# A change to a kernel

A Trainium2 kernel in Tile for eight cores. Each change is traced through the code before it is run; then its result is given, and at the end why.

## The inputs

From the reference program:

~~~python
D_MODEL = 1024
BATCH = 1
SEQ = 256
DEPTH = 2
HEAD_DIM = 64
A_HEADS = 8
A_KV = 2
B_HEADS = 8
B_KV = 2
C_HEADS = 4
C_KV = 2
C_V_DIM = 2 * HEAD_DIM
WINDOW = 128
BLOCK = 128
GRID_W = 64
ROPE_THETA = 10000.0
NUM_BUCKETS = 32
MAX_DISTANCE = 128
N_BIAS_HEADS = B_HEADS + C_HEADS
D_FF = 2816
N_BRANCH = 3
BRANCH_WIDTH = 512
EPS = 1e-6
A_Q_W = A_HEADS * HEAD_DIM
A_KV_W = A_KV * HEAD_DIM
B_Q_W = B_HEADS * HEAD_DIM
B_KV_W = B_KV * HEAD_DIM
C_Q_W = C_HEADS * 2 * HEAD_DIM
C_K_W = C_KV * 2 * HEAD_DIM
C_V_W = C_KV * C_V_DIM
IN_SIZES = (A_Q_W, A_KV_W, A_KV_W, B_Q_W, B_KV_W, B_KV_W, C_Q_W, C_K_W, C_V_W, N_BRANCH * D_MODEL)
IN_COLS = sum(IN_SIZES)
kernel_name = "hybrid_gated_axial_window_diff_attn_encoder"
_drawn_inputs = setup_float32
def setup_float32(seed: int = 0) -> dict:
    key = jax.random.key(0)
    ks = jax.random.split(key, 24)
    f32 = jnp.float32
    nrm = lambda k, shape, sc: jax.random.normal(k, shape, f32) * sc
    gain = lambda k, shape: 1.0 + 0.02 * jax.random.normal(k, shape, f32)
    return {
        "x": jax.random.normal(ks[0], (BATCH, SEQ, D_MODEL), f32),
        "rel_bias": nrm(ks[1], (NUM_BUCKETS, N_BIAS_HEADS), 0.5),
        "norm_ffn1": gain(ks[2], (DEPTH, D_MODEL)),
        "w_ffn1_in": nrm(ks[3], (DEPTH, D_MODEL, 2 * D_FF), D_MODEL ** -0.5),
        "w_ffn1_out": nrm(ks[4], (DEPTH, D_FF, D_MODEL), D_FF ** -0.5),
        "norm_mix": gain(ks[5], (DEPTH, D_MODEL)),
        "w_in": nrm(ks[6], (DEPTH, D_MODEL, IN_COLS), D_MODEL ** -0.5),
        "qnorm_a": gain(ks[7], (DEPTH, HEAD_DIM)),
        "knorm_a": gain(ks[8], (DEPTH, HEAD_DIM)),
        "sink_b": nrm(ks[9], (DEPTH, B_HEADS), 0.5),
        "lam_q1": nrm(ks[10], (DEPTH, HEAD_DIM), 0.1),
        "lam_k1": nrm(ks[11], (DEPTH, HEAD_DIM), 0.1),
        "lam_q2": nrm(ks[12], (DEPTH, HEAD_DIM), 0.1),
        "lam_k2": nrm(ks[13], (DEPTH, HEAD_DIM), 0.1),
        "subln_c": gain(ks[14], (DEPTH, C_V_DIM)),
        "w_branch": nrm(ks[15], (DEPTH, N_BRANCH, BRANCH_WIDTH, D_MODEL), BRANCH_WIDTH ** -0.5),
        "w_out": nrm(ks[16], (DEPTH, D_MODEL, D_MODEL), D_MODEL ** -0.5),
        "norm_ffn2": gain(ks[17], (DEPTH, D_MODEL)),
        "w_ffn2_in": nrm(ks[18], (DEPTH, D_MODEL, 2 * D_FF), D_MODEL ** -0.5),
        "w_ffn2_out": nrm(ks[19], (DEPTH, D_FF, D_MODEL), D_FF ** -0.5),
        "norm_final": gain(ks[20], (D_MODEL,)),
    }
def setup_float32(seed=0):
    import zlib
    import numpy as np
    out = dict(_drawn_inputs(seed))
    spreads = {}
    factors = {'norm_ffn1': 4.113,
     'norm_mix': 2.676,
     'qnorm_a': 8.0,
     'knorm_a': 8.0,
     'sink_b': 64.0,
     'lam_k1': 2.851,
     'subln_c': 5.198,
     'norm_ffn2': 5.449,
     'norm_final': 8.796}
    for name, (base, spread) in spreads.items():
        noise = np.random.default_rng([zlib.crc32(name.encode()), seed]).standard_normal(out[name].shape)
        drawn = base * np.exp(spread * noise) if base else spread * noise
        out[name] = __import__('jax').numpy.asarray(drawn.astype(out[name].dtype))
    for name, factor in factors.items():
        out[name] = (out[name] * factor).astype(out[name].dtype)
    return out
def setup_inputs():
    return {k: jnp.asarray(v).astype(jnp.bfloat16) for k, v in setup_float32(0).items()}
~~~

## The kernel

This version passes the check below. Parts that the changes do not touch are left out, as marked.

~~~python
import math
import ml_dtypes
import numpy as np
import concourse.bass as bass
import concourse.tile as tile
from concourse import mybir
BF = mybir.dt.bfloat16
F32 = mybir.dt.float32
FH = mybir.dt.float16
ALU = mybir.AluOpType
ACTF = mybir.ActivationFunctionType
AX = mybir.AxisListType
# ... lines 13 to 38 left out
def _tables():
    bf = ml_dtypes.bfloat16
    rel = np.arange(-255, 256)
    oh = np.zeros((33, 1024), np.float32)
# ... lines 43 to 56 left out
    cs = np.stack([cos, sin], 0).reshape(2, 2, 128, 64).transpose(2, 0, 1, 3)
# ... lines 58 to 63 left out
def kernel(tc: tile.TileContext, ins: dict, outs: list) -> None:
    nc = tc.nc
    out = outs[0]
    pid = nc.partition_id()
    kvg = pid // 4
    head_c = pid // 2
# ... lines 70 to 73 left out
    d_idf = nc.inline_tensor(t_idf, name="c_idf")
    d_oh = nc.inline_tensor(t_oh, name="c_oh")
    d_cs = nc.inline_tensor(t_cs, name="c_cs")
# ... lines 77 to 84 left out
    ):
        def bank(name):
            return pp.tile([128, 512], F32, name=name, tag="bank")
        def bankb(name, dt=FH):
            return pp.tile([128, 1024], dt, name=name, tag="bank")
        class Queue:
# ... lines 91 to 93 left out
            def add(self, key, o, i):
                self.todo.append((key, o, i))
            def issue(self, n=1000, pace=2, after=None):
                dep = lambda d, on: tc.add_manual_dep(
                    d.ins, on.ins.name,
                    mybir.DependencyInfo(mybir.DependencyClass.Sync, mybir.DependencyReason.DATA), reason="pace")
                for _ in range(min(n, len(self.todo))):
                    _k, o, i = self.todo.pop(0)
                    d = nc.sync.dma_start(out=o, in_=i)
                    if after is not None:
                        dep(d, after)
                        after = None
                    self.done.append(d)
                    if pace and len(self.done) > pace:
                        dep(d, self.done[-1 - pace])
            def flush(self, key):
                last = max([j for j, t in enumerate(self.todo) if t[0] == key], default=-1)
                self.issue(last + 1)
        Q = Queue()
        lastpe = [None]
        def mm(*a, **k):
            lastpe[0] = nc.tensor.matmul(*a, **k)
# ... lines 116 to 125 stand in the diff
        idh = cp.tile([128, 128], FH, name="idh")
        idf = cp.tile([128, 128], F32, name="idf")
        g1 = cp.tile([128, 8], BF, name="g1")
        tabb = cp.tile([33, 2], BF, name="tabb")
        oh = cp.tile([33, 1024], BF, name="oh")
        nc.vector.memset(tabb[32:33, :], 1.0)
        nc.sync.dma_start(out=x_tok[:, 0, :], in_=xv[0])
        nc.sync.dma_start(out=idb[:], in_=d_idb[:])
        nc.sync.dma_start(out=g1[:], in_=ins["norm_ffn1"][0].rearrange("(p k) -> p k", k=8))
        nc.gpsimd.tensor_copy(idh[:], idb[:])
# ... lines 136 to 147 left out
        def load_mix(l):
            wq[l] = wm.tile([128, 8, 256], BF, name=f"wq{l}", tag="wq")
            wkv[l] = wm.tile([128, 8, 128], BF, name=f"wkv{l}", tag="wkv")
            wg[l] = wm.tile([128, 8, 384], BF, name=f"wg{l}", tag="wg")
            wbr[l] = wm.tile([128, 3, 4, 128], BF, name=f"wbr{l}", tag="wbr")
            wmx[l] = wm.tile([128, 8, 128], BF, name=f"wmx{l}", tag="wmx")
            src = ins["w_in"][l].rearrange("(k p) c -> p k c", p=128)
            u = pid // 2
            g = pid % 2
            c_ab = 512 + pid * 64 + (pid // 4) * 512
            c_c = 2048 + u * 64 + g * 128 + (pid // 4) * 128
            Q.add(f"wkv{l}", wkv[l][:, :, 0:64], src[:, :, bass.ds(c_ab, 64)])
            Q.add(f"wkv{l}", wkv[l][:, :, 64:128], src[:, :, bass.ds(c_c, 64)])
            Q.add(f"wq{l}", wq[l][:, :, 0:64], src[:, :, bass.ds(pid * 64, 64)])
            Q.add(f"wq{l}", wq[l][:, :, 64:128], src[:, :, bass.ds(1536 + head_c * 128, 64)])
            Q.add(f"wq{l}", wq[l][:, :, 128:192], src[:, :, bass.ds(768 + pid * 64, 64)])
            Q.add(f"wq{l}", wq[l][:, :, 192:256], src[:, :, bass.ds(1600 + head_c * 128, 64)])
            for n in range(3):
                for k in range(0, 8, 4):
                    Q.add(f"wg{l}", wg[l][:, k:k + 4, n * 128:(n + 1) * 128],
                         src[:, k:k + 4, bass.ds(GATE0 + n * 1024 + pid * 128, 128)])
            for n in range(2):
                Q.add(f"wbr{l}", wbr[l][:, n], ins["w_branch"][l, n].rearrange("(p q) c -> p q c", q=4))
            Q.add(f"wbr{l}", wbr[l][:, 2], ins["w_branch"][l, 2].rearrange("(j p) c -> p j c", p=128))
            Q.add(f"wmx{l}", wmx[l][:], ins["w_out"][l].rearrange("(p q) c -> p q c", q=8))
# ... lines 173 to 188 stand in the diff
        nc.vector.memset(mhalf[:], -0.5)
        def rpow(o, i, n):
# ... lines 191 to 195 left out
        xT, R = [None, None], [None, None]
        gcf = cp.tile([128, 6], F32, name="gcf")
        gcc = cp.tile([128, 6], F32, name="gcc")
        xo, xg = [None, None], [None, None]
        def start(h):
            xt = sp.tile([128, 8, 128], FH, name=f"xt0{h}", tag=f"xt0{h}", bufs=1)
            src = x_tok[:, h, :].rearrange("p (c k) -> p c k", k=8)
            for a in range(2):
                pt = bankb("pt", BF)
# ... lines 205 to 216 left out
        def own_slice():
            for i, c in enumerate((0, 2, 5, 1, 3)):
                nc.vector.tensor_copy(gcf[:, i:i + 1], gcb[:, c:c + 1])
            for i, c in enumerate([1.0, 0.5, 1.0, 1.0, 0.5]):
                nc.vector.tensor_scalar(out=gcc[:, i:i + 1], in0=gcf[:, i:i + 1], scalar1=c, scalar2=None, op0=ALU.mult)
            for h in range(2):
                xg[h] = sp.tile([128, 128], F32, name=f"xg{h}", tag=f"xg{h}", bufs=2)
                nc.gpsimd.tensor_scalar(out=xg[h][:], in0=xo[h][:], scalar1=gcf[:, 0:1], scalar2=None, op0=ALU.mult)
        def own_x():
            pt = bankb("pto", BF)
            for h in range(2):
                xc = sp.tile([128, 128], BF, name="xc", tag="xc")
                nc.vector.tensor_copy(xc[:], x_tok[:, h, bass.ds(pid * 128, 128)])
                nc.tensor.transpose(pt[:, h * 128:(h + 1) * 128], xc[:], idb[:])
# ... lines 231 to 242 stand in the diff
        snk8 = cp.tile([128, 2], F32, name="snk8")
# ... lines 244 to 258 stand in the diff
                nc.sync.dma_start(out=biasB[:, n, :], in_=scratch[0, o:o + 128 * 511].rearrange("(p f) -> p f", f=511)[:, 0:256])
            nc.sync.dma_start(out=biasC[:], in_=scratch[1, bass.ds(255 - qb * 128, 128 * 511)].rearrange("(p f) -> p f", f=511)[:, 0:256])
        def gain_tables(l):
            for u in range(2):
                g = qkg[:, u, l, :]
                nc.vector.tensor_tensor(out=gcs[:, u, l, 0], in0=cs[:, 0], in1=g.unsqueeze(1).to_broadcast([128, 2, 64]), op=ALU.mult)
                for t in range(2):
                    w = lambda v: v.rearrange("p h (e s i) -> p h e s i", s=2, i=16)[:, :, :, t, :]
# ... lines 267 to 274 stand in the diff
                out=lp[:].rearrange("p i l d -> p (i l d)"),
                in0=lmb[:, 0:2, :].rearrange("p i d -> p (i d)"),
                in1=lmb[:, 2:4, :].rearrange("p i d -> p (i d)"), op=ALU.mult)
            ls = sp.tile([128, 2, 2], F32, name="ls", tag="ls", bufs=1)
            nc.vector.tensor_reduce(out=ls[:], in_=lp[:], axis=AX.X, op=ALU.add)
            le = sp.tile([128, 2, 2], F32, name="le", tag="le", bufs=1)
            nc.scalar.activation(le[:].rearrange("p i l -> p (i l)"), ls[:].rearrange("p i l -> p (i l)"), ACTF.Exp)
            nc.vector.tensor_tensor(out=nlam[:], in0=le[:, 1, :], in1=le[:, 0, :], op=ALU.subtract)
            for l in range(2):
                li = 0.8 - 0.6 * math.exp(-0.3 * l)
                nc.vector.tensor_scalar(out=nlam[:, l:l + 1], in0=nlam[:, l:l + 1], scalar1=-li, scalar2=None, op0=ALU.add)
                nc.vector.tensor_scalar(out=slf[:, l:l + 1], in0=slb[:, l:l + 1], scalar1=1.0 - li, scalar2=None, op0=ALU.mult)
            nc.vector.tensor_copy(snk[:], snkb[:])
            nc.vector.tensor_scalar(out=snk8[:], in0=snkb[:], scalar1=8.0, scalar2=None, op0=ALU.mult)
# ... lines 289 to 291 left out
        rX = [[rt(f"rX{i}{h}", [128, 8, 128]) for h in range(2)] for i in range(2)]
        rS = [[rt(f"rS{i}{h}", [128, 8, 1], F32) for h in range(2)] for i in range(6)]
        rK = [[rt(f"rK{i}{h}", [128, 8, 128]) for h in range(2)] for i in range(2)]
        rYA = [rt("rYA", [128, 4, 256])] * 2
# ... lines 296 to 300 left out
        for grp in (rH, rX, rS, rK):
            for a in grp:
                every += [t[:] for t in a]
        every += [rYA[0][:], rYB[0][:], rYC[0][:]]
# ... lines 305 to 323 stand in the diff
                s = next(sems)
                inc = cc.remote_dma_broadcast_einops(dst, src, remote_sem=s, **kw)
                cc.wait_inc(s, inc, acquire=[dst])
            def gather(dst, src):
                send(dst, src, repeat="R p f -> S p R f")
            def post(h, ps, c, ni, rx, rs):
                four = ni != 0 and ni != 3
                xs = sp.tile([128, 128], FH, name="xs", tag=f"xp{h}")
                nc.vector.scalar_tensor_tensor(xs[:], ps, gcc[:, ni:ni + 1], xg[h][:], op0=ALU.mult, op1=ALU.add)
                gather(rx[h][:], xs[:])
# ... lines 334 to 350 stand in the diff
                    R[h] = new_r(st[:], h, f"p{ni}{h}")
                takes[h] = take
                sums_[h] = sums
# ... lines 354 to 365 stand in the diff
                    Q.flush(f"wi{self.f}")
                    self.pa[h] = bank("pa")
                    for k in range(8):
                        mm(self.pa[h][:, 0:256], xT[h][:, k, :], self.view(k, 0, 8), start=k == 0, stop=k == 7)
                def in_b(self, h):
                    self.pb[h] = bank("pb")
                    o = self.pb[h][:, 0:448].rearrange("p (s c) -> p s c", s=2)
# ... lines 373 to 407 stand in the diff
                    if a == 0:
                        self.ps = bank("po")
                        if self.finish is final:
                            nc.tensor.matmul(self.ps[:, 0:128], xo[h][:], idf[:], start=True, stop=False)
                    ps = self.ps
                    for j in range(a, b):
                        if self.finish is final:
                            mm(ps[:, 0:128], rH[0][h][:, j, :], w[:, j, :], start=False, stop=j == 21)
                        else:
                            mm(ps[:, 0:128], w[:, j, :], rH[0][h][:, j, :], start=j == 0, stop=j == 21)
                    if b == 22:
                        self.finish(h, ps[:, 0:128])
                def in_all(self):
                    for h in range(2):
                        self.pa[h] = bank("pa")
                        self.pb[h] = bank("pb")
                    for k in range(8):
                        for h in range(2):
                            o = self.pb[h][:, 0:448].rearrange("p (s c) -> p s c", s=2)
                            mm(self.pa[h][:, 0:256], xT[h][:, k, :], self.view(k, 0, 8), start=k == 0, stop=k == 7)
# ... lines 428 to 462 stand in the diff
                    self.actv(0, 1)
                    self.in_a(1)
                    burst(self.bursts[1])
                    takes[1]()
                    self.tr(0, 1)
                    self.actv(1, 0)
# ... lines 469 to 476 stand in the diff
                        self.out(1, 0, 22)
# ... lines 478 to 483 stand in the diff
            def normrope(u, l, h, src, dst, nm):
                sc = sp.tile([128, 1], F32, name="sc" + nm, tag=f"sc{nm}{h}")
                jk = sp.tile([128, 64], BF, name="jk" + nm, tag="jk" + nm)
                nc.scalar.activation(jk[:], src, ACTF.Square, scale=0.125, accum_out=sc[:])
                a = sp.tile([128, 64], F32, name="ra" + nm, tag="ra" + nm)
                nc.vector.tensor_tensor(out=a[:], in0=src, in1=gcs[:, u, l, 0, h], op=ALU.mult)
                b = sp.tile([128, 64], F32, name="rb" + nm, tag="rb" + nm)
                v = lambda t: t.rearrange("p (e s i) -> p e s i", s=2, i=16)
                for t in range(2):
                    nc.vector.tensor_tensor(out=v(b[:])[:, :, t, :], in0=v(src)[:, :, 1 - t, :], in1=v(gcs[:, u, l, 1, h])[:, :, t, :], op=ALU.mult)
                nc.vector.tensor_scalar(out=sc[:], in0=sc[:], scalar1=EPS, scalar2=None, op0=ALU.add)
# ... lines 495 to 498 left out
            def mixer(l, finish, bursts):
                Wq, Wk, Wg, Wb, Wm = wq[l], wkv[l], wg[l], wbr[l], wmx[l]
# ... lines 501 to 503 left out
                tg = [sp.tile([128, 384], F32, name="tg", tag=f"tg{h}", bufs=1) for h in range(2)]
# ... lines 505 to 508 left out
                kTa = sp.tile([64, 256], FH, name="kTa", tag="kTa")
                ka = sp.tile([128, 2, 64], FH, name="ka", tag="ka")
# ... lines 511 to 515 left out
                def kvproj(h):
                    Q.flush(f"wkv{l}")
                    pk = bank("pk")
                    for k in range(8):
                        mm(pk[:, 0:128], xT[h][:, k, :], Wk[:, k, :], start=k == 0, stop=k == 7)
                    kvs = sp.tile([128, 128], FH, name="kvs", tag=f"kvs{h}")
                    nc.scalar.copy(kvs[:], pk[:, 0:128])
                    gather(rK[l][h][:], kvs[:])
                def qproj(h):
                    Q.flush(f"wq{l}")
                    pq = bank("pq")
                    for k in range(8):
                        mm(pq[:, 0:256], xT[h][:, k, :], Wq[:, k, :], start=k == 0, stop=k == 7)
                    return pq
# ... lines 530 to 543 stand in the diff
                def ktrans(h):
                    pkT = bankb("pkT")
                    for u in range(3):
                        nc.tensor.transpose(pkT[:, u * 128:(u + 1) * 128], kv[h][:, u, :], idh[:])
                    nc.vector.tensor_copy(kTc[64:128, :, h * 128:(h + 1) * 128], pkT[64:128, 0:256].rearrange("p (m t) -> p m t", m=2))
                    nc.scalar.copy(kTb[:, h * 128:(h + 1) * 128], pkT[0:64, 256:384])
                def rowmax(u, n):
                    nc.vector.tensor_reduce(out=mx[u][:, n:n + 1], in_=S[u][:, n * 256:(n + 1) * 256], axis=AX.X, op=ALU.max)
                def negmax(u):
                    if u == "B":
                        nc.vector.tensor_scalar(out=mx[u][:], in0=mx[u][:], scalar1=snk8[:, l:l + 1], scalar2=-0.125, op0=ALU.max, op1=ALU.mult)
# ... lines 555 to 564 left out
                def scale_tr(u):
# ... lines 566 to 568 left out
                    for n in range(2):
                        for kb in range(2):
                            nc.tensor.transpose(ppt[:, kb * 256 + n * 128:kb * 256 + (n + 1) * 128], P[u][:, n, kb * 128:(kb + 1) * 128], idh[:])
                    PT = sp.tile([128, 2, 256], FH, name="PT", tag="PT" + u, bufs=1)
# ... lines 573 to 575 left out
                def pv(u, PT, v, dst):
                    py = bank("py")
                    for kb in range(2):
                        nc.tensor.matmul(py[0:64, 0:256], kv[kb][:, v, 0:64], PT[:, kb, :], start=kb == 0, stop=kb == 1)
                    ys = sp.tile([64, 256], FH, name="ys", tag="ys" + u)
# ... lines 581 to 605 stand in the diff
                pqT = bankb("pqT")
                for h in range(2):
                    for m in range(2):
# ... lines 609 to 617 stand in the diff
                for m in range(2):
                    o = S["C"][:, m * 256:(m + 1) * 256]
                    nc.tensor.matmul(o, idb[:], biasC[:], start=True, stop=False)
                    nc.tensor.matmul(o, qTc[64:128, m, :], kTc[64:128, m, :], start=False, stop=True)
                for n in range(2):
# ... lines 623 to 649 stand in the diff
                dg = sp.tile([128, 2, 128], FH, name="dg", tag="dg")
                nc.vector.tensor_scalar(out=dg[:, 0, :], in0=idh[:], scalar1=rs["C"][:, 0:1], scalar2=None, op0=ALU.mult)
                nc.vector.tensor_scalar(out=dg[:, 1, :], in0=idh[:], scalar1=lr[:], scalar2=None, op0=ALU.mult)
                pct = bank("pct")
                for kb in range(2):
                    for m in range(2):
                        nc.tensor.matmul(pct[:, kb * 128:(kb + 1) * 128], P["C"][:, m, kb * 128:(kb + 1) * 128], dg[:, m, :], start=m == 0, stop=m == 1)
# ... lines 657 to 662 stand in the diff
                expo("A", 0)
                po = bank("poc")
                for kb in range(2):
                    nc.tensor.matmul(po[:, 0:128], cT[:, kb, :], kv[kb][:, 2:4, 64:128], start=kb == 0, stop=kb == 1)
                so = sp.tile([128, 1], F32, name="so", tag="so")
# ... lines 668 to 676 stand in the diff
                pv("B", PTB, 3, rYB[l])
                norm("A")
# ... lines 679 to 692 stand in the diff
                def branch(h, n):
                    for q in range(4):
                        if n == 2:
                            lhs = rYC[l][:, 2 * q + h, :]
                        else:
                            lhs = (rYA if n == 0 else rYB)[l][:, q, h * 128:(h + 1) * 128]
                        nc.tensor.matmul(pb[h][:, n * 128:(n + 1) * 128], lhs, Wb[:, n, q, :], start=q == 0, stop=q == 3)
                def gate(h, a, b):
                    nc.vector.scalar_tensor_tensor(m[h][:, a * 128:b * 128], tg[h][:, a * 128:b * 128], 1.0, pb[h][:, a * 128:b * 128], op0=ALU.add, op1=ALU.mult)
# ... lines 702 to 708 left out
                for h in range(2):
                    branch(h, 0)
                    gate(h, 0, 1)
                    pm = bank("pm")
                    for n in (1, 2, 0):
                        nc.tensor.matmul(pm[:, 0:128], m[h][:, n * 128:(n + 1) * 128], idh[:], start=n == 1, stop=n == 0)
                    mT = sp.tile([128, 128], FH, name="mT", tag=f"mT{h}")
                    nc.vector.tensor_copy(mT[:], pm[:, 0:128])
                    send(rM[l][h][:], mT[:], repeat="R (i q) f -> S (R i) q f", sizes={"q": 8})
                def wout(h):
                    pw = bank("pw")
                    for q in range(8):
                        mm(pw[:, 0:128], Wm[:, q, :], rM[l][h][:, q, :], start=q == 0, stop=q == 7)
# ... lines 722 to 732 stand in the diff
                gather(rF[h][:], xs[:])
                jf = sp.tile([128, 128], BF, name="jf", tag="jf")
                sb = sp.tile([128, 1], F32, name="sbf", tag=f"sbf{h}")
                nc.scalar.activation(jf[:], ps, ACTF.Square, scale=1.0 / 32, accum_out=sb[:])
                gather(rFs[h][:], sb[:])
                ends.append(lambda: final2(h))
            def final2(h):
                st = sp.tile([128, 1], F32, name="stf", tag=f"stf{h}")
                nc.vector.tensor_reduce(out=st[:], in_=rFs[h][:].rearrange("p r o -> p (r o)"), axis=AX.X, op=ALU.add)
                nc.vector.tensor_scalar(out=st[:], in0=st[:], scalar1=EPS, scalar2=None, op0=ALU.add)
                r = new_r(st[:], h, f"f{h}")
                ot = sp.tile([128, D], BF, name="ot", tag=f"xt0{h}", bufs=1)
                nc.vector.tensor_scalar(out=ot[:], in0=rF[h][:].rearrange("p r f -> p (r f)"), scalar1=r[:], scalar2=None, op0=ALU.mult)
                (nc.sync if h == 0 else nc.scalar).dma_start(out=out[0, h * 128:(h + 1) * 128, :], in_=ot[:])
            def fin(c, ni, rx, rs):
# ... lines 748 to 760 stand in the diff
~~~

## The check

Each version is built for the chip and then run in the instruction-level simulator with its race detector on. The run must end, and the outputs must be finite and agree with the reference within bounds. A version can fail by a data race, a semaphore race, a deadlock, NaN or inf, wrong values, a read of memory that it has not written, or a refusal by the build. The simulator fills memory that was never written with NaN and refuses most reads of bytes that still belong to an earlier tile. Tile gives a tile its slot at its first write; tiles of one tag take their slots in the order in which the code first writes them, while other ready work may be reordered; a deadlock over slots is found when the kernel is built.

## Change 1, to the kernel above

~~~diff
--- before.py
+++ after.py
@@ -116,10 +116,12 @@
         def burst(n, pace=3):
             if n:
                 Q.issue(n, pace=pace, after=lastpe[0])
+        wz = cp.tile([128, 512], BF, name="wz")
+        nc.vector.memset(wz[:], 0.0)
         def warm(n):
             w = bank("warm")
             for _ in range(n):
-                nc.tensor.matmul(w[:], idb[:], x_tok[:, 0, 0:512], start=True, stop=True)
+                nc.tensor.matmul(w[:], wz[:, 0:128], wz[:], start=True, stop=True)
         x_tok = cp.tile([128, 2, D], BF, name="x_tok")
         xv = ins["x"][0].rearrange("(h p) d -> h p d", p=128)
         idb = cp.tile([128, 128], BF, name="idb")
@@ -173,16 +175,30 @@
         load_ffn(0, 0, "ffn1")
         nc.sync.dma_start(out=x_tok[:, 1, :], in_=xv[1])
         Q.issue(8, pace=0)
+        nc.sync.dma_start(out=tabb[0:32, 0:1], in_=ins["rel_bias"][:, bass.ds(pid, 1)])
+        nc.sync.dma_start(out=tabb[0:32, 1:2], in_=ins["rel_bias"][:, bass.ds(head_c + 8, 1)])
+        nc.sync.dma_start(out=oh[:], in_=d_oh[:])
+        Q.issue(3, pace=0)
+        load_mix(0)
+        Q.issue(6, pace=0)
         gcb = cp.tile([128, 6], BF, name="gcb")
         with nc.allow_non_contiguous_dma(reason="small per-partition gains"):
             for i, n in enumerate(["norm_mix", "norm_ffn2", "norm_ffn1"]):
                 nc.sync.dma_start(out=gcb[:, 2 * i:2 * i + 2], in_=ins[n][:, bass.ds(pid * 128, 128)].rearrange("l p -> p l"))
-        Q.issue(3, pace=0)
-        load_mix(0)
-        Q.issue(6)
-        nc.sync.dma_start(out=tabb[0:32, 0:1], in_=ins["rel_bias"][:, bass.ds(pid, 1)])
-        nc.sync.dma_start(out=tabb[0:32, 1:2], in_=ins["rel_bias"][:, bass.ds(head_c + 8, 1)])
-        nc.sync.dma_start(out=oh[:], in_=d_oh[:])
+        slb = cp.tile([128, 2], BF, name="slb")
+        snkb = cp.tile([128, 2], BF, name="snkb")
+        gfin = cp.tile([128, 128], BF, name="gfin")
+        cs = cp.tile([128, 2, 2, 64], F32, name="cs")
+        qkg = cp.tile([128, 2, 2, 64], BF, name="qkg")
+        lmb = cp.tile([128, 4, 128], BF, name="lmb")
+        nc.sync.dma_start(out=cs[:], in_=d_cs[:])
+        for i, n in enumerate(["qnorm_a", "knorm_a"]):
+            nc.sync.dma_start(out=qkg[:, i].rearrange("p l d -> p (l d)"), in_=ins[n].rearrange("l d -> (l d)").partition_broadcast(128))
+        for i, n in enumerate(["lam_q1", "lam_q2", "lam_k1", "lam_k2"]):
+            nc.sync.dma_start(out=lmb[:, i, :], in_=ins[n].rearrange("l d -> (l d)").partition_broadcast(128))
+        with nc.allow_non_contiguous_dma(reason="small per-partition gains"):
+            nc.sync.dma_start(out=slb[:], in_=ins["subln_c"].rearrange("l p -> p l"))
+            nc.sync.dma_start(out=snkb[:], in_=ins["sink_b"][:, bass.ds(pid, 1)].rearrange("l o -> (l o)").partition_broadcast(128))
         ones_b = cp.tile([128, 1], BF, name="ones_b")
         nc.vector.memset(ones_b[:], 1.0)
         mhalf = cp.tile([128, 2], F32, name="mhalf")
@@ -231,12 +247,6 @@
             for h in range(2):
                 xo[h] = sp.tile([128, 128], F32, name=f"xo{h}", tag=f"xo{h}", bufs=2)
                 nc.vector.tensor_copy(xo[h][:], pt[:, h * 128:(h + 1) * 128])
-        slb = cp.tile([128, 2], BF, name="slb")
-        snkb = cp.tile([128, 2], BF, name="snkb")
-        gfin = cp.tile([128, 128], BF, name="gfin")
-        cs = cp.tile([128, 2, 2, 64], F32, name="cs")
-        qkg = cp.tile([128, 2, 2, 64], BF, name="qkg")
-        lmb = cp.tile([128, 4, 128], BF, name="lmb")
         slf = cp.tile([128, 2], F32, name="slf")
         nlam = cp.tile([128, 2], F32, name="nlam")
         snk = cp.tile([128, 2], F32, name="snk")
@@ -244,15 +254,20 @@
         biasB = cp.tile([128, 2, 256], BF, name="biasB")
         biasC = cp.tile([128, 256], BF, name="biasC")
         gcs = cp.tile([128, 2, 2, 2, 2, 64], F32, name="gcs")
+        vbs = []
         def tables_a():
             for i in range(2):
                 rep = sp.tile([33, 128], BF, name="rep", tag="rep")
                 nc.vector.tensor_copy(rep[:], tabb[:, i:i + 1].to_broadcast([33, 128]))
                 pv = bank("pv")
-                mm(pv[:], rep[:], oh[:, i * 512:(i + 1) * 512], start=True, stop=True)
+                nc.tensor.matmul(pv[:], rep[:], oh[:, i * 512:(i + 1) * 512], start=True, stop=True)
+                vbs.append(pv)
+        def tables_a1():
+            for i, pv in enumerate(vbs):
                 vb = sp.tile([128, 512], BF, name="vb", tag="vb")
                 nc.scalar.copy(vb[:], pv[:])
                 nc.sync.dma_start(out=scratch[i, 0:128 * 512].rearrange("(p f) -> p f", f=512), in_=vb[:])
+            tables_a2()
         def tables_a2():
             for n in range(2):
                 o = 255 - 128 * n
@@ -267,8 +282,6 @@
                     gr = g.rearrange("p (e s i) -> p e s i", s=2, i=16)[:, :, 1 - t, :]
                     for h in range(2):
                         nc.vector.tensor_tensor(out=w(gcs[:, u, l, 1])[:, h], in0=w(cs[:, 1])[:, h], in1=gr, op=ALU.mult)
-        def tables_b():
-            gain_tables(0)
         def tables_c():
             lp = sp.tile([128, 2, 2, 64], F32, name="lp", tag="lp", bufs=1)
             nc.vector.tensor_tensor(
@@ -305,19 +318,6 @@
         rFs = [rt(f"rFs{h}", [128, 8, 1], F32) for h in range(2)]
         every += [t[:] for t in rFs]
         NSEM = 72
-        def more_loads():
-            nc.sync.dma_start(out=cs[:], in_=d_cs[:])
-            for i, n in enumerate(["qnorm_a", "knorm_a"]):
-                nc.sync.dma_start(out=qkg[:, i].rearrange("p l d -> p (l d)"), in_=ins[n].rearrange("l d -> (l d)").partition_broadcast(128))
-        def more_loads2():
-            tables_a2()
-            for i, n in enumerate(["lam_q1", "lam_q2", "lam_k1", "lam_k2"]):
-                nc.sync.dma_start(out=lmb[:, i, :], in_=ins[n].rearrange("l d -> (l d)").partition_broadcast(128))
-            with nc.allow_non_contiguous_dma(reason="small per-partition gains"):
-                nc.sync.dma_start(out=slb[:], in_=ins["subln_c"].rearrange("l p -> p l"))
-                nc.sync.dma_start(out=snkb[:], in_=ins["sink_b"][:, bass.ds(pid, 1)].rearrange("l o -> (l o)").partition_broadcast(128))
-            nc.sync.dma_start(out=gfin[:], in_=ins["norm_final"][bass.ds(pid * 128, 128)].partition_broadcast(128))
-            nc.sync.dma_start(out=idf[:], in_=d_idf[:])
         with tc.collective(replica_groups=G, shared_outs=every, sems=NSEM) as cc:
             sems = iter(cc.sems)
             def send(dst, src, **kw):
@@ -334,17 +334,23 @@
                 xn = sp.tile([128, 128], F32, name=f"xn{h}", tag=f"xo{h}", bufs=2)
                 nc.vector.scalar_tensor_tensor(xn[:], ps, c, xo[h][:], op0=ALU.mult, op1=ALU.add)
                 sq = sp.tile([128, 128], BF, name="sq", tag=f"sq{h}")
-                nc.scalar.activation(sq[:], xn[:], ACTF.Square, scale=(1.0 / 16 if four else 1.0 / 32))
+                square = lambda: nc.scalar.activation(sq[:], xn[:], ACTF.Square, scale=(1.0 / 16 if four else 1.0 / 32))
+                if h == 0:
+                    square()
                 xo[h] = xn
                 def sums():
+                    if h == 1:
+                        square()
                     pb = bank("pss")
                     nc.tensor.matmul(pb[:, 0:1], sq[:], ones_b[:], start=True, stop=True)
                     sb = sp.tile([128, 1], F32, name="sb", tag=f"sb{h}")
                     nc.vector.tensor_scalar(out=sb[:], in0=pb[:, 0:1], scalar1=(0.5 if four else 0.125) * EPS, scalar2=None, op0=ALU.add)
                     gather(rs[h][:], sb[:])
+                def late():
                     if ni + 1 < 5:
                         xg[h] = sp.tile([128, 128], F32, name=f"xg{h}", tag=f"xg{h}", bufs=2)
                         nc.gpsimd.tensor_scalar(out=xg[h][:], in0=xn[:], scalar1=gcf[:, ni + 1:ni + 2], scalar2=None, op0=ALU.mult)
+                late_[h] = late
                 def take():
                     st = sp.tile([128, 1], F32, name="st", tag=f"st{h}")
                     nc.vector.tensor_reduce(out=st[:], in_=rs[h][:].rearrange("p r o -> p (r o)"), axis=AX.X, op=ALU.add)
@@ -354,12 +360,13 @@
                 xT[h] = rx[h]
             takes = [lambda: None, lambda: None]
             sums_ = [lambda: None, lambda: None]
+            late_ = [lambda: None, lambda: None]
             ends = []
             STEP = ((0, 8), (8, 16), (16, 22))
             class Ffn:
                 def __init__(self, f, finish, bursts=(0, 0, 0)):
                     self.f, self.finish, self.bursts = f, finish, bursts
-                    self.pa, self.pb, self.r2, self.act = {}, {}, {}, {}
+                    self.pa, self.pb, self.r2, self.act, self.th, self.ag, self.pt = {}, {}, {}, {}, {}, {}, {}
                 def view(self, k, a, b):
                     return wi[self.f][:, k].rearrange("p s (i j) -> p s i j", j=22)[:, :, :, a:b]
                 def in_a(self, h):
@@ -373,35 +380,44 @@
                     for a, b, c, n in ((8, 16, 0, 128), (16, 22, 128, 96)):
                         for k in range(8):
                             mm(o[:, :, c:c + n], xT[h][:, k, :], self.view(k, a, b), start=k == 0, stop=k == 7)
-                def actv(self, h, piece):
+                def gu(self, h, piece):
                     rh = R[h]
                     if piece == 0:
                         self.r2[h] = sp.tile([128, 1], F32, name="r2", tag=f"r2{h}")
                         nc.vector.tensor_tensor(out=self.r2[h][:], in0=rh[:], in1=rh[:], op=ALU.mult)
                         self.act[h] = sp.tile([128, FR], FH, name="act", tag="act")
-                        ps, n, o = self.pa[h], 128, 0
-                    else:
-                        ps, n, o = self.pb[h], 224, 128
-                    th = sp.tile([128, n], F32, name="th", tag=f"th{piece}")
+                    ps, n = (self.pa[h], 128) if piece == 0 else (self.pb[h], 224)
+                    th = sp.tile([128, n], F32, name="th", tag=f"th{piece}{h}")
                     nc.scalar.activation(th[:], ps[:, 0:n], ACTF.Tanh, scale=rh[:])
-                    ag = sp.tile([128, n], F32, name="ag", tag=f"ag{piece}")
-                    nc.vector.scalar_tensor_tensor(ag[:], th[:], 1.0, ps[:, 0:n], op0=ALU.add, op1=ALU.mult)
-                    nc.vector.scalar_tensor_tensor(self.act[h][:, o:o + n], ps[:, n:2 * n], self.r2[h][:], ag[:], op0=ALU.mult, op1=ALU.mult)
-                def tr(self, h, piece):
+                    ag = sp.tile([128, n], F32, name="ag", tag=f"ag{piece}{h}")
+                    nc.vector.scalar_tensor_tensor(ag[:], ps[:, n:2 * n], self.r2[h][:], ps[:, 0:n], op0=ALU.mult, op1=ALU.mult)
+                    self.th[h, piece], self.ag[h, piece] = th, ag
+                def fin_act(self, h, piece):
+                    o, n = (0, 128) if piece == 0 else (128, 224)
+                    nc.vector.scalar_tensor_tensor(self.act[h][:, o:o + n], self.th[h, piece][:], 1.0, self.ag[h, piece][:], op0=ALU.add, op1=ALU.mult)
+                def actv(self, h, piece):
+                    self.gu(h, piece)
+                    self.fin_act(h, piece)
+                def trp(self, h, piece):
                     pt = bankb("pta")
-                    lst = [0] if piece == 0 else [1, 2]
-                    for t in lst:
+                    for t in ([0] if piece == 0 else [1, 2]):
                         n = 128 if t < 2 else 96
                         nc.tensor.transpose(pt[0:n, t * 128:(t + 1) * 128], self.act[h][:, t * 128:t * 128 + n], idh[:])
-                    for t in lst:
+                    self.pt[h, piece] = pt
+                def trc(self, h, piece, eng=("v", "v", "s")):
+                    pt = self.pt[h, piece]
+                    for t in ([0] if piece == 0 else [1, 2]):
                         n = 128 if t < 2 else 96
                         aT = sp.tile([128, 128], FH, name="aT", tag=f"aT{t}{h}")
-                        if t < 2:
-                            nc.vector.tensor_copy(aT[:], pt[:, t * 128:(t + 1) * 128])
+                        if eng[t] == "v":
+                            nc.vector.tensor_copy(aT[0:n, :], pt[0:n, t * 128:(t + 1) * 128])
                         else:
                             nc.scalar.copy(aT[0:n, :], pt[0:n, t * 128:(t + 1) * 128])
                         a, b = STEP[t]
                         send(rH[0][h][:, a:b, :], aT[0:n, :], repeat="R (i q) f -> S (R i) q f", sizes={"q": b - a})
+                def tr(self, h, piece):
+                    self.trp(h, piece)
+                    self.trc(h, piece)
                 def out(self, h, a, b):
                     Q.flush(f"wo{self.f}")
                     w = wo[self.f]
@@ -428,35 +444,46 @@
                             mm(o[:, :, 0:128], xT[h][:, k, :], self.view(k, 8, 16), start=k == 0, stop=k == 7)
                             mm(o[:, :, 128:224], xT[h][:, k, :], self.view(k, 16, 22), start=False, stop=k == 7, skip_group_check=True)
                 def run_first(self):
+                    warm(7)
                     t0 = start(0)
                     t1 = start(1)
                     own_x()
                     t0()
                     t1()
-                    more_loads()
                     self.in_all()
-                    self.actv(0, 0)
-                    self.tr(0, 0)
-                    self.actv(0, 1)
-                    self.tr(0, 1)
-                    self.actv(1, 0)
-                    self.tr(1, 0)
-                    self.actv(1, 1)
-                    self.tr(1, 1)
+                    tables_a()
+                    warm(4)
+                    e = ("s", "v", "s")
+                    self.gu(0, 0)
+                    self.gu(0, 1)
+                    self.fin_act(0, 0)
+                    self.trp(0, 0)
+                    self.fin_act(0, 1)
+                    self.gu(1, 0)
+                    self.trc(0, 0, e)
+                    self.trp(0, 1)
+                    self.gu(1, 1)
+                    self.fin_act(1, 0)
+                    self.trc(0, 1, e)
+                    self.trp(1, 0)
+                    self.fin_act(1, 1)
+                    self.trc(1, 0, e)
+                    self.trp(1, 1)
+                    self.trc(1, 1, e)
+                    tables_a1()
                     own_slice()
-                    tables_a()
-                    warm(6)
+                    gain_tables(0)
+                    warm(3)
                     self.out(0, 0, 22)
-                    burst(self.bursts[2])
                     self.out(1, 0, 8)
                     sums_[0]()
                     self.out(1, 8, 22)
-                    tables_b()
+                    tables_c()
                 def run(self):
                     self.in_a(0)
                     burst(self.bursts[0])
+                    takes[0]()
                     sums_[1]()
-                    takes[0]()
                     self.actv(0, 0)
                     self.in_b(0)
                     self.tr(0, 0)
@@ -469,8 +496,11 @@
                     self.in_b(1)
                     self.tr(1, 0)
                     self.actv(1, 1)
+                    late_[0]()
+                    late_[1]()
                     self.out(0, 0, 16)
-                    self.tr(1, 1)
+                    if self.finish is final:
+                        self.tr(1, 1)
                     self.out(0, 16, 22)
                     burst(self.bursts[2])
                     if self.finish is final:
@@ -478,6 +508,7 @@
                         ends[0]()
                         ends[1]()
                     else:
+                        self.tr(1, 1)
                         self.out(1, 0, 8)
                         sums_[0]()
                         self.out(1, 8, 22)
@@ -530,14 +561,22 @@
                 def qevac(h, pq):
                     nc.vector.tensor_scalar(out=qa[:, h, :], in0=pq[:, 0:64], scalar1=R[h][:], scalar2=None, op0=ALU.mult)
                     nc.scalar.activation(qt[:, h, 64:256], pq[:, 64:256], ACTF.Copy, scale=R[h][:])
-                def gates(h):
+                pgt, gk = [], [0]
+                def gate_start():
+                    for h in range(2):
+                        pgt.append(bank("pgt"))
+                def fill(n):
                     Q.flush(f"wg{l}")
-                    rh = sp.tile([128, 1], F32, name="rhm", tag=f"rhm{h}")
-                    nc.vector.tensor_scalar(out=rh[:], in0=R[h][:], scalar1=0.5, scalar2=None, op0=ALU.mult)
-                    pgt = bank("pgt")
-                    for k in range(8):
-                        mm(pgt[:, 0:384], xT[h][:, k, :], Wg[:, k, :], start=k == 0, stop=k == 7)
-                    return lambda: nc.scalar.activation(tg[h][:], pgt[:, 0:384], ACTF.Tanh, scale=rh[:])
+                    for _ in range(n):
+                        if gk[0] < 16:
+                            h, k = gk[0] // 8, gk[0] % 8
+                            mm(pgt[h][:, 0:384], xT[h][:, k, :], Wg[:, k, :], start=k == 0, stop=k == 7)
+                            gk[0] += 1
+                def gate_end():
+                    for h in range(2):
+                        rh = sp.tile([128, 1], F32, name="rhm", tag=f"rhm{h}")
+                        nc.vector.tensor_scalar(out=rh[:], in0=R[h][:], scalar1=0.5, scalar2=None, op0=ALU.mult)
+                        nc.scalar.activation(tg[h][:], pgt[h][:, 0:384], ACTF.Tanh, scale=rh[:])
                 def take_kv(h):
                     nc.vector.tensor_scalar(out=kv[h][:], in0=rK[l][h][:].rearrange("p (u g) f -> p u g f", g=2)[:, :, bass.ds(kvg, 1), :].rearrange("p u o f -> p (u o) f"),
                                             scalar1=R[h][:], scalar2=None, op0=ALU.mult)
@@ -581,25 +620,21 @@
                     nc.scalar.copy(ys[:], py[0:64, 0:256])
                     send(dst[:], ys[:], repeat="R (i q) f -> S (R i) q f", sizes={"q": 4})
                 kvproj(0)
-                burst(bursts[0])
                 sums_[1]()
                 pq0 = qproj(0)
                 takes[0]()
+                kvproj(1)
+                pq1 = qproj(1)
+                burst(6, 3)
                 qevac(0, pq0)
                 nq0 = normrope(0, l, 0, qa[:, 0, :], qt[:, 0, 0:64], "q")
-                kvproj(1)
+                take_kv(0)
+                ktrans(0)
                 nq0()
-                pq1 = qproj(1)
                 takes[1]()
                 qevac(1, pq1)
-                if l == 0:
-                    more_loads2()
-                burst(bursts[1])
-                take_kv(0)
-                ktrans(0)
                 nq1 = normrope(0, l, 1, qa[:, 1, :], qt[:, 1, 0:64], "q")
                 nk0 = normrope(1, l, 0, kv[0][:, 0, 0:64], ka[:, 0, :], "k")
-                tg0 = gates(0)
                 nq1()
                 S["C"] = bank("SC")
                 S["B"] = bank("SB")
@@ -609,9 +644,9 @@
                         nc.tensor.transpose(pqT[:, m * 256 + h * 128:m * 256 + (h + 1) * 128], qt[:, h, m * 128:(m + 1) * 128], idh[:])
                 nc.vector.tensor_copy(qTc[64:128, :, :], pqT[64:128, 0:512].rearrange("p (m t) -> p m t", m=2)[:, :, bass.ds(qb * 128, 128)])
                 nc.scalar.copy(qTlo[:].rearrange("p m t -> p (m t)"), pqT[0:64, 0:512])
-                if l == 0:
-                    tables_c()
                 nk0()
+                burst(bursts[0], 6)
+                gate_start()
                 take_kv(1)
                 ktrans(1)
                 nk1 = normrope(1, l, 1, kv[1][:, 0, 0:64], ka[:, 1, :], "k")
@@ -623,27 +658,26 @@
                     o = S["B"][:, n * 256:(n + 1) * 256]
                     nc.tensor.matmul(o, idb[:], biasB[:, n, :], start=True, stop=False)
                     nc.tensor.matmul(o, qTlo[:, 1, n * 128:(n + 1) * 128], kTb[:], start=False, stop=True)
-                tg1 = gates(1)
-                burst(bursts[2])
                 rowmax("C", 0)
                 rowmax("C", 1)
                 negmax("C")
                 expo("C", 0)
                 expo("C", 1)
+                nk1()
+                pka = bankb("pka")
+                for h in range(2):
+                    nc.tensor.transpose(pka[0:64, h * 128:(h + 1) * 128], ka[:, h, :], idh[:])
                 rowmax("B", 0)
+                nc.vector.tensor_copy(kTa[:], pka[0:64, 0:256])
                 rowmax("B", 1)
                 negmax("B")
                 expo("B", 0)
                 expo("B", 1)
-                nk1()
-                pka = bankb("pka")
-                for h in range(2):
-                    nc.tensor.transpose(pka[0:64, h * 128:(h + 1) * 128], ka[:, h, :], idh[:])
-                nc.vector.tensor_copy(kTa[:], pka[0:64, 0:256])
                 S["A"] = bank("SA")
                 for n in range(2):
                     nc.tensor.matmul(S["A"][:, n * 256:(n + 1) * 256], qTlo[:, 0, n * 128:(n + 1) * 128], kTa[:], start=True, stop=True)
-                warm(3)
+                fill(5)
+                burst(bursts[1], 6)
                 norm("C")
                 lr = sp.tile([128, 1], F32, name="lr", tag="lr")
                 nc.vector.tensor_tensor(out=lr[:], in0=rs["C"][:, 1:2], in1=nlam[:, l:l + 1], op=ALU.mult)
@@ -657,6 +691,7 @@
                 rowmax("A", 0)
                 rowmax("A", 1)
                 negmax("A")
+                fill(2)
                 cT = sp.tile([128, 2, 128], FH, name="cT", tag="cT")
                 nc.vector.tensor_copy(cT[:].rearrange("p k q -> p (k q)"), pct[:, 0:256])
                 norm("B")
@@ -668,9 +703,8 @@
                 jo = sp.tile([128, 128], BF, name="jo", tag="jo")
                 nc.scalar.activation(jo[:], po[:, 0:128], ACTF.Square, scale=1.0 / math.sqrt(128.0), accum_out=so[:])
                 expo("A", 1)
-                tg0()
-                tg1()
                 PTB = scale_tr("B")
+                fill(3)
                 nc.vector.tensor_scalar(out=so[:], in0=so[:], scalar1=EPS, scalar2=None, op0=ALU.add)
                 ro = sp.tile([128, 1], F32, name="ro", tag="ro")
                 rpow(ro[:], so[:], 1)
@@ -679,14 +713,19 @@
                 PTA = scale_tr("A")
                 on = sp.tile([128, 128], FH, name="on", tag="on")
                 nc.vector.tensor_scalar(out=on[:], in0=po[:, 0:128], scalar1=ro[:], scalar2=None, op0=ALU.mult)
+                fill(2)
                 pot = bankb("pot")
                 nc.tensor.transpose(pot[:, 0:128], on[:], idh[:])
                 yc = sp.tile([128, 128], FH, name="yc", tag="yc")
                 nc.vector.tensor_scalar(out=yc[:], in0=pot[:, 0:128], scalar1=slf[:, l:l + 1], scalar2=None, op0=ALU.mult)
+                pv("A", PTA, 1, rYA[l])
                 gather(rYC[l][:], yc[:])
-                pv("A", PTA, 1, rYA[l])
-                burst(bursts[3])
-                warm(6)
+                fill(16)
+                gate_end()
+                late_[0]()
+                late_[1]()
+                burst(bursts[2], 2)
+                warm(2)
                 Q.flush(f"wbr{l}")
                 Q.flush(f"wmx{l}")
                 pb, m = {}, {}
@@ -722,11 +761,12 @@
                     finish(h, pw[:, 0:128])
                 if l == 0:
                     gain_tables(1)
-                warm(6)
+                warm(5)
                 wout(0)
                 wout(1)
-                warm(6)
+                warm(3)
                 sums_[0]()
+                warm(3)
             def final(h, ps):
                 xs = sp.tile([128, 128], FH, name="xsf", tag=f"xsf{h}")
                 nc.vector.tensor_tensor(out=xs[:], in0=ps, in1=gfin[:], op=ALU.mult)
@@ -748,13 +788,15 @@
                 return lambda h, ps: post(h, ps, c, ni, rx, rs)
             E = mybir.EngineType
             with tc.manual_schedule(engines={E.PE, E.Activation, E.DVE, E.Pool, E.SP}):
-                Ffn(0, fin(1.0, 0, rX[0], rS[0]), (0, 0, 2)).run_first()
+                Ffn(0, fin(1.0, 0, rX[0], rS[0])).run_first()
                 load_ffn(1, 0, "ffn2")
                 load_ffn(2, 1, "ffn1")
-                mixer(0, fin(0.5, 1, rX[1], rS[1]), (4, 10, 10, 6))
+                mixer(0, fin(0.5, 1, rX[1], rS[1]), (9, 6, 11))
+                nc.sync.dma_start(out=gfin[:], in_=ins["norm_final"][bass.ds(pid * 128, 128)].partition_broadcast(128))
+                nc.sync.dma_start(out=idf[:], in_=d_idf[:])
                 load_mix(1)
-                Ffn(1, fin(1.0, 2, rX[0], rS[2]), (3, 3, 0)).run()
-                Ffn(2, fin(1.0, 3, rX[1], rS[3]), (0, 0, 2)).run()
+                Ffn(1, fin(1.0, 2, rX[0], rS[2]), (3, 0, 0)).run()
+                Ffn(2, fin(1.0, 3, rX[1], rS[3]), (3, 0, 0)).run()
                 load_ffn(3, 1, "ffn2")
-                mixer(1, fin(0.5, 4, rX[0], rS[4]), (4, 4, 6, 5))
+                mixer(1, fin(0.5, 4, rX[0], rS[4]), (6, 5, 4))
                 Ffn(3, final).run()
~~~

### Trace

1. Hunks in order.
- `warm` reads new tile `wz` instead of `idb` and `x_tok`.
- The loads of `tabb`, `oh`, `gcb`, `cs`, `qkg`, `lmb`, `slb` and `snkb` move up on SP.
- `tables_a` splits: its matmuls fill two `pv` banks, and `tables_a1` evacuates them later and calls `tables_a2`.
- `tables_b`, `more_loads` and `more_loads2` go. `gfin` and `idf` load after mixer 0.
- `post` defers `square` for h=1 and moves the `xg` write into `late`.
- `actv` becomes `gu` plus `fin_act`, with new operand pairs and tags `th{piece}{h}` and `ag{piece}{h}`. `tr` becomes `trp` plus `trc`.
- `run_first` and `run` are reordered.
- `gates` becomes `gate_start`, `fill` and `gate_end`. The mixer and its bursts are reordered.

2. `warm`: `wz` is [128,512] BF. `nc.vector.memset(wz[:], 0.0)` precedes every call. The stationary operand is 128x128, and 512 fp32 outputs fill one bank. Nobody reads the result. This closes.

3. Are the moved loads written before their readers?
- `gain_tables(0)` reads `cs` and `qkg`; both DMAs now stand before `run_first`.
- `tables_c` reads `lmb`, `slb` and `snkb`, also loaded earlier.
- `own_slice` reads `gcb`, loaded earlier.
- `gfin` is read in `final`, and `idf` in `out` under `self.finish is final`; both belong to Ffn 3, after their DMAs.
- The printed lines show no earlier reader.

4. Does the scratch round trip stay ordered? `tables_a1` writes `scratch[i, ...]` from `vb`, and `tables_a2` reads it next on SP. The Trainium skill's DMA page says that a shared queue does not order a write before a dependent read, so a completion wait is needed. Tile draws that edge if scratch is tracked. Its definition is left out, and nothing printed shows it untracked.

5. PSUM banks in `run_first`. After `in_all`, pa0, pb0, pa1 and pb1 are live (4). `tables_a` adds two `pv` banks (6) and `warm(4)` one that frees itself. `gu(0,0)` and `gu(0,1)` are the last readers of pa0 and pb0, so at `trp(0,0)` the live set is pa1, pb1, two pv and one pta: 5. At `trp(0,1)` pb1 and the pv banks are still live, and one or two pta. At `trp(1,1)` the count is two pv plus at most two pta. Eight banks exist and the peak is 7. Every release comes from an instruction earlier in program order, so no cycle forms here.

6. Mixer gates. `fill(5)` writes pgt[0] with k=0..4, `fill(2)` k=5,6. `fill(3)` finishes h=0 with k=7 (count 8) and writes pgt[1] with k=0,1 (count 10). `fill(2)` reaches 12 and `fill(16)` stops at 16 by `if gk[0] < 16`. Start is k==0 and stop k==7 for each h, so both groups are complete. They lie in separate banks. At `fill(3)` the live banks are SA, pgt[0], pgt[1], poc and a transpose bank: five. `gate_end` writes `tg` before `gate` reads it.

7. Can a peer overwrite `xT` under the later gate matmuls? In mixer 0 `xT` is rX[0], next sent by Ffn 1's `post`. That needs every core's rX[1] gather, made after its `gate`, which reads `tg`, which reads pgt. The chain closes it. For rH[0][h], a peer's next send needs `xT[h]` from all cores, and each core posts that only after its `out` for that h.

8. `late`: `post` for ni reads `xg[h]`. Ffn 0 takes it from `own_slice`. In the mixer both `late_` calls precede `finish`, and in `run` they precede `out(0, 0, 16)`. For ni=4 `if ni + 1 < 5` skips the write, and Ffn 3 does not call `post`. In `run`, `takes[0]()` ahead of `sums_[1]()` waits for rs[0], which every core sent at the end of the previous stage. `square` for h=1 runs inside `sums` just before the matmul that reads `sq`.

9. Bursts. Before: 6 issued, then 2 in Ffn 0 and 4+10+10+6 in mixer 0, 38 in all. After: 6, then 6+9+6+11, again 38. The prefetch reaches no further at the end of mixer 0, and the tuples of three match the indices used. No send is added or removed, so the semaphores are consumed as before.

10. Operands of `gu`. The old lines were `ag = (th + 1) * ps[:, 0:n]` and `act = ps[:, n:2 * n] * r2 * ag`: one PSUM tensor each. The new line is `nc.vector.scalar_tensor_tensor(ag[:], ps[:, n:2 * n], self.r2[h][:], ps[:, 0:n], op0=ALU.mult, op1=ALU.mult)`. Is either tensor input in SBUF? `ps` is `self.pa[h]` or `self.pb[h]`, both from `bank(...)`, which allocates from `pp`, and both are matmul outputs; so both inputs are PSUM. `self.r2[h]` is a [128,1] SBUF pointer and does not count.

11. The Trainium skill's PSUM page says a VectorE instruction may take at most one tensor input from PSUM, and that given two, trn2 reads the second as zeros and reports no error. With piece 0, n=128: in1 is columns 0:128, read as 0. Then ag = (up * r2) * 0 = 0. Piece 1, n=224, behaves alike.

12. Consequence. `fin_act` computes (th + 1) * 0 = 0 for all 352 columns. The transposes and sends carry zeros, and `out` adds nothing to the residual. This holds for both halves in all four FFNs, with every value finite. Nothing rescues it: no copy to SBUF precedes the line, and other PSUM-reading operations (`post` with `xg`, `gate` with `tg`, `final` with `gfin`) pair one PSUM input with one SBUF input.

13. Space. `wz` adds 1024 bytes per partition, and the th/ag tags double, a few KiB. The pool sizes are left out, so no total can be formed.

14. `trc` copies `aT[0:n, :]` from `pt[0:n, ...]`, and the send takes the same 0:n. With t=2, n=96 and b-a=6, 16 partition groups fit as before.

15. Weighing. Orders, banks, cross-core reuse and the queue counts close. The two-PSUM-input instruction is certain on every schedule. It could instead be refused as an illegal operand, or be computed plainly by a simulator that does not follow the zero read, and neither can be settled from these lines. By the stated chip behaviour the forecast is finite but wrong outputs, because every FFN contributes nothing.

Verdict before the run: it gives wrong values (chance of passing: 38 in 100).

### Result

The version was refused by the build.

~~~text
AssertionError: scalar_tensor_tensor: in0 and in1 cannot both be in PSUM; an instruction reads at most one non-scalar input from PSUM (copy one to SBUF first)
~~~

## Trying a fix

Step 10 found it: the refused `scalar_tensor_tensor` is the `ag` line of `gu`, where in0 `ps[:, n:2 * n]` and in1 `ps[:, 0:n]` both lie in PSUM. The repair scales the first into SBUF tile `ag`, then multiplies it there by the second. No other printed line pairs two PSUM inputs.

~~~diff
--- before.py
+++ after.py
@@ -391,5 +391,6 @@
                     nc.scalar.activation(th[:], ps[:, 0:n], ACTF.Tanh, scale=rh[:])
                     ag = sp.tile([128, n], F32, name="ag", tag=f"ag{piece}{h}")
-                    nc.vector.scalar_tensor_tensor(ag[:], ps[:, n:2 * n], self.r2[h][:], ps[:, 0:n], op0=ALU.mult, op1=ALU.mult)
+                    nc.vector.tensor_scalar(out=ag[:], in0=ps[:, n:2 * n], scalar1=self.r2[h][:], scalar2=None, op0=ALU.mult)
+                    nc.vector.tensor_tensor(out=ag[:], in0=ag[:], in1=ps[:, 0:n], op=ALU.mult)
                     self.th[h, piece], self.ag[h, piece] = th, ag
                 def fin_act(self, h, piece):
~~~

Each VectorE instruction in `gu` now has one PSUM tensor input, and the product is unchanged up to fp32 rounding. The in-place write names the same elements as its input and adds no tile or bank. The build stopped before slots and space were judged, so the doubled `th` and `ag` tags, `wz`, or the new order in the mixer could still hide a second fault. The counts of banks and queued loads close, so passing is likelier. Chance of passing: 76 in 100.

The patched version passed the check.

The patched version passed the check; it was not run on a chip. The patch cures the fault and keeps the regrouping. It gives up the single fused instruction, so `gu` has one more VectorE instruction. Copying one `ps` slice into SBUF first would also mend it. The forecast's "Each VectorE instruction in `gu` now has one PSUM tensor input" is too wide: the `self.r2[h]` product reads only `rh`, so the limit is at most one.

## Why change 1 failed

A VectorE instruction may take at most one tensor input from PSUM, whatever columns or banks the inputs name; the Trainium skill's PSUM page gives this limit, and a per-partition scalar does not count. The kernel before the change reads the same banks but was protected by its operand pairs: `th[:]` with `ps[:, 0:n]`, then `ps[:, n:2 * n]` with `ag[:]`, one PSUM tensor each.

On a chip. The build refuses this version, so no program exists and nothing reaches a chip.

The trace in hindsight. Steps 10 and 11 found the exact instruction and rule. Step 15 went wrong in ranking: it named the refusal ("It could instead be refused as an illegal operand"), yet forecast finite wrong values. Steps 11 and 12 followed the operands into a run, which assumes that the build accepts them. That was not checked. Both operands come visibly from `bank(...)` and differ only in a static column slice, so a builder can see the violation when the line is traced. The check lists a refusal by the build as a way to fail, and it comes before any output value exists. Step 12's zeros were never reached.

Step 1 is false for one tile: it lists `gcb` among the loads that move up on SP, but the diff moves `gcb` down, behind `tabb`, `oh`, `Q.issue(3, pace=0)`, `load_mix(0)` and `Q.issue(6, pace=0)`. Step 3 still holds, because the load stays ahead of `own_slice`.

Step 9 is right at 38 against 38 but stops at mixer 0. The later bursts were not counted: 3+3+2 and 4+4+6+5 before, 3+3 and 6+5+4 plus the fixed `burst(6, 3)` after. They make 27 each. The patched version passed, so no second fault lay behind the refusal for this check.

To carry over. When a Vector expression is regrouped, list the memory of each tensor input of every new instruction; two PSUM tensor inputs in one VectorE instruction, whether in one bank or in two, break the limit. Here the build refused the `scalar_tensor_tensor` for it, so weigh a refusal before any computed value.
